# A change to a kernel

A Trainium2 kernel in Tile. Each change is traced through the code before it is run; then its result is given, and at the end why.

## The inputs

From the reference program:

~~~python
D_MODEL = 1024
BATCH = 1
SEQ = 512
DEPTH = 1
MIX_WIDTH = D_MODEL
HEAD_DIM = 64
ATTN_WIDTH = MIX_WIDTH // 2
N_Q_HEADS = ATTN_WIDTH // HEAD_DIM
N_KV_HEADS = 2
KV_GROUP = N_Q_HEADS // N_KV_HEADS
KV_WIDTH = N_KV_HEADS * HEAD_DIM
WINDOW = 128
ATTN_BLOCK = 128
LRU_WIDTH = MIX_WIDTH - ATTN_WIDTH
LRU_BLOCKS = 8
LRU_BLOCK_W = LRU_WIDTH // LRU_BLOCKS
CONV_WIDTH = 4
LRU_C = 8.0
IN_SPLITS = [ATTN_WIDTH, ATTN_WIDTH + KV_WIDTH, ATTN_WIDTH + 2 * KV_WIDTH, ATTN_WIDTH + 2 * KV_WIDTH + LRU_WIDTH]
IN_COLS = ATTN_WIDTH + 2 * KV_WIDTH + 2 * LRU_WIDTH
N_EXPERTS = 32
TOP_K = 4
D_EXPERT = D_MODEL
SWIGLU_LIMIT = 7.0
SWIGLU_ALPHA = 1.702
MOE_BLOCK = 256
EPS = 1e-6
kernel_name = "hymba_griffin_swa_sink_moe_adaln"
_drawn_inputs = setup_inputs
def setup_inputs(seed: int = 0) -> dict:
    key = jax.random.key(seed)
    ks = jax.random.split(key, 26)
    L, D, E, F = DEPTH, D_MODEL, N_EXPERTS, D_EXPERT
    nrm = lambda k, shape, s: jax.random.normal(k, shape, jnp.float32) * s
    a0 = jax.random.uniform(ks[13], (L, LRU_WIDTH), jnp.float32, minval=0.9, maxval=0.999)
    root = a0 ** (1.0 / LRU_C)
    return {
        "x": nrm(ks[0], (BATCH, SEQ, D), 1.0),
        "c": nrm(ks[1], (BATCH, D), 1.0),
        "w_ada": nrm(ks[2], (L, D, 6 * D), 0.5 * D ** -0.5),
        "b_ada": nrm(ks[3], (L, 6 * D), 0.02),
        "g_mix": 1.0 + nrm(ks[4], (L, D), 0.05),
        "w_in": nrm(ks[5], (L, D, IN_COLS), D ** -0.5),
        "conv_w": nrm(ks[6], (L, CONV_WIDTH, LRU_WIDTH), CONV_WIDTH ** -0.5),
        "conv_b": nrm(ks[7], (L, LRU_WIDTH), 0.02),
        "w_rg_a": nrm(ks[8], (L, LRU_BLOCKS, LRU_BLOCK_W, LRU_BLOCK_W), LRU_BLOCK_W ** -0.5),
        "b_rg_a": nrm(ks[9], (L, LRU_BLOCKS, LRU_BLOCK_W), 0.02),
        "w_rg_x": nrm(ks[10], (L, LRU_BLOCKS, LRU_BLOCK_W, LRU_BLOCK_W), LRU_BLOCK_W ** -0.5),
        "b_rg_x": nrm(ks[11], (L, LRU_BLOCKS, LRU_BLOCK_W), 0.02),
        "lru_lambda": jnp.log(root) - jnp.log1p(-root),
        "sinks": nrm(ks[12], (L, N_Q_HEADS), 0.5),
        "g_attn_out": 1.0 + nrm(ks[14], (L, ATTN_WIDTH), 0.05),
        "g_lru_out": 1.0 + nrm(ks[15], (L, LRU_WIDTH), 0.05),
        "w_out": nrm(ks[16], (L, MIX_WIDTH, D), MIX_WIDTH ** -0.5),
        "g_ffn": 1.0 + nrm(ks[17], (L, D), 0.05),
        "w_router": nrm(ks[18], (L, D, E), D ** -0.5),
        "b_router": nrm(ks[19], (L, E), 0.01),
        "w_gu": nrm(ks[20], (L, E, D, 2 * F), D ** -0.5),
        "b_gu": nrm(ks[21], (L, E, 2 * F), 0.02),
        "w_down": nrm(ks[22], (L, E, F, D), F ** -0.5),
        "b_down": nrm(ks[23], (L, E, D), 0.02),
        "g_final": 1.0 + nrm(ks[24], (D,), 0.05),
    }
def setup_inputs(seed=0):
    import zlib
    import numpy as np
    out = dict(_drawn_inputs(seed))
    spreads = {}
    factors = {'b_rg_a': 33.232,
     'b_rg_x': 7.266,
     'sinks': 8.0,
     'b_router': 3.459,
     'b_gu': 8.0,
     'b_down': 8.0}
    for name, (base, spread) in spreads.items():
        noise = np.random.default_rng([zlib.crc32(name.encode()), seed]).standard_normal(out[name].shape)
        drawn = base * np.exp(spread * noise) if base else spread * noise
        out[name] = __import__('jax').numpy.asarray(drawn.astype(out[name].dtype))
    for name, factor in factors.items():
        out[name] = (out[name] * factor).astype(out[name].dtype)
    return out
~~~

## The kernel

This version passes the check below. Parts that the changes do not touch are left out, as marked.

~~~python
from contextlib import ExitStack
import concourse.bass as bass
import concourse.tile as tile
from concourse import mybir
from concourse._compat import with_exitstack
FT = mybir.dt.float32
BF = mybir.dt.bfloat16
FR = mybir.dt.float32r
I32 = mybir.dt.int32
U32 = mybir.dt.uint32
AF = mybir.ActivationFunctionType
OP = mybir.AluOpType
# ... lines 13 to 16 left out
S = 512
D = 1024
NT = 4
KD = 8
HD = 64
NE = 32
# ... lines 23 to 25 left out
NSLOT = 21
DEPTH = 4
EARLY = 6
# ... lines 29 to 32 left out
def block_kernel(ctx, tc, x, c, w_ada, b_ada, g_mix, w_in, conv_w, conv_b, w_rg_a, b_rg_a, w_rg_x,
# ... lines 34 to 36 left out
    V, A, PE, G = nc.vector, nc.scalar, nc.tensor, nc.gpsimd
    MS = bass.MemoryType
    keep = ctx.enter_context(tc.tile_pool(name="keep", bufs=1))
    wk = ctx.enter_context(tc.tile_pool(name="work", bufs=1))
    ring = ctx.enter_context(tc.tile_pool(name="ring", bufs=1))
    dram = ctx.enter_context(tc.tile_pool(name="dram", bufs=1, space=MS.DRAM))
    h2_d = dram.tile([S, D], FT, name="h2_d")
    x1_d = dram.tile([S * 4, 256], FT, name="x1_d")
    mod_d = dram.tile([2, 2 * D], FT, name="mod_d")
    ctx.enter_context(tc.manual_schedule())
    psp = ctx.enter_context(tc.tile_pool(name="psum", bufs=1, space=MS.PSUM))
    pall = psp.tile([128, 8, 512], FT, name="pall")
    turn = {"b": 0, "t": 0, "s": 0}
    def bank():
        turn["b"] = (turn["b"] + 1) % 6
        return pall[:, turn["b"], :]
    def tr():
        turn["t"] ^= 1
        return pall[:, 6 + turn["t"], :]
    def slot(i, name="wc"):
        return ring.tile([128, 2048], FT, name=name, tag=f"r{i}")
    class Carve:
        def __init__(self, i):
            self.t, self.o = slot(i, f"small{i}"), 0
        def tile(self, shape, dt, name=None, **kw):
            n = 1
            for d in shape[1:]:
                n *= d
            w = n if dt != BF else n // 2
            v = self.t[:shape[0], self.o:self.o + w]
            self.o += (w + 7) // 8 * 8
            assert self.o <= 2048, name
            v = v if dt == FT else v.bitcast(dt)
            if len(shape) == 3:
                v = v.rearrange("p (a b) -> p a b", a=shape[1])
            if len(shape) == 4:
                v = v.rearrange("p (a b c) -> p a b c", a=shape[1], b=shape[2])
            return v
    pa, pb, pc, pm = [Carve(i) for i in (17, 18, 19, 20)]
    a4 = [wk.tile([128, D], FT, name=f"a{i}") for i in range(NA4)]
    a4 += [pc.tile([128, D], FT) for i in range(NA4, 7)]
    xg = wk.tile([128, D], FT, name="xg")
    gt1 = wk.tile([128, KD, 128], FT, name="gt1", tag="xT", bufs=1).rearrange("p k n -> p (k n)")
    kT0 = wk.tile([128, 512], FT, name="kT", tag="bg", bufs=1)
    vv = pb.tile([128, 512], FT, name="vv").rearrange("p (t n) -> p t n", t=NT)
    def s2():
        turn["s"] ^= 1
        i = turn["s"]
        return a4[4 + i // 2][:, (i % 2) * 512:(i % 2) * 512 + 512]
# ... lines 86 to 89 left out
    for r0, ap in ((R_C, r128(c)), (R_GMIX, r128(g_mix)), (R_SH, r128(b_ada)[:16])):
        A.dma_start(rows[r0:r0 + ap.shape[0]], ap)
    xs = a4[:4]
    for tb in range(NT):
        nc.sync.dma_start(xs[tb], x[0, tb * 128:(tb + 1) * 128, :])
    def load_ada(g, k, i):
        w = slot(i)
        nc.sync.dma_start(w, w_ada[0, k * 128:(k + 1) * 128, g * 2048:(g + 1) * 2048])
        return w
    def load_cols(i, s):
        w = slot(s).rearrange("p (k n) -> p k n", k=KD)
        nc.sync.dma_start(w, w_in[0, :, i * 256:(i + 1) * 256].rearrange("(k p) n -> p k n", p=128))
        return w
    def load_first(j):
        ws = []
        for h in range(2):
            w = slot(2 + 2 * j + h).rearrange("p (k n) -> p k n", k=KD)
# ... lines 107 to 117 left out
    jp = pb.tile([128, 128], I32, name="jp")
    G.iota(jp, pattern=[[1, 128]], base=0, channel_multiplier=-1)
# ... lines 120 to 122 left out
    G.memset(xg[:, 512:], 0.0)
# ... lines 124 to 126 left out
    wr = pb.tile([128, KD, NE], FT, name="wr")
    brb = pm.tile([128, NE], FT, name="brb")
    btg = keep.tile([128, 768], FT, name="btg")
    def rep_rows(dst, src, off, dims, n=32):
        G.dma_start(dst, bass.AP(tensor=src.tensor, offset=src.offset + off, ap=[[0, n]] + dims))
    for r0, ap in (
# ... lines 133 to 136 left out
        G.dma_start(rows2[r0 - 32:r0 - 32 + ap.shape[0]], ap)
# ... lines 138 to 142 left out
    for nm, src in (("a", w_rg_a), ("x", w_rg_x)):
        G.dma_start(wg[nm], src[0].rearrange("(b two) i j -> (two i) b j", two=2))
# ... lines 145 to 149 left out
    A.activation(xg[:, 0:32], ones, AF.Sqrt)
    cols = pm.tile([128, R_END], FT, name="cols")
    def turn_rows(src, r0, n):
        pt = tr()
        PE.transpose(pt[:, :n], src, ident[:n, :n])
# ... lines 155 to 161 left out
    def rstd_of(dst, ssq, n, w, E=V):
        v = wk.tile([128, w], FT, name="rv", tag=f"rv{w}", bufs=2)
        q = wk.tile([128, w], FT, name="rq", tag=f"rq{w}", bufs=2)
        V.tensor_scalar(v, ssq, 1.0 / n, EPS, op0=OP.mult, op1=OP.add)
        A.activation(q, v, AF.Sqrt)
# ... lines 167 to 170 left out
        E.tensor_mul(dst, q, v)
    ssq = pm.tile([128, NT, 2], FT, name="ssq")
    rs1 = pm.tile([128, NT], FT, name="rs1")
    hts = [slot(i, "hT").rearrange("p (k n) -> p k n", k=4) for i in range(2)]
# ... lines 175 to 177 left out
    def split(h, l, v, E=V):
        A.activation(h, v, AF.Copy)
        E.tensor_tensor(l, v, h, op=OP.subtract)
    def parts(i, sh, sl):
        hi[i], lo[i] = [slot(s, "wp").rearrange("p (k n) -> p k n", k=KD).bitcast(FR) for s in (sh, sl)]
# ... lines 183 to 186 left out
    def split_part(i, k0, k1, E=V):
        split(hi[i][:, k0:k1, :], lo[i][:, k0:k1, :], wi[i][:, k0:k1, :], E)
# ... lines 189 to 194 left out
    def hcol(k, sl=slice(0, S)):
        return hhs[k // 4][:, k % 4, sl], hls[k // 4][:, k % 4, sl]
    mrow0 = [xg[:, i * 256:i * 256 + 256] for i in range(2)]
    mcol0 = pb.tile([128, 2, 2], FT)
    pconv = [pall[:, i, :] for i in range(4)]
    sh1c = pm.tile([128, KD], FT, name="sh1c")
    g1c = pm.tile([128, KD], FT, name="g1c")
# ... lines 202 to 205 left out
    def ada12(g, k0, k1):
        p = tr()
        for k in range(k0, k1):
            for j in range(4):
                PE.matmul(p[32 * j:32 * j + 32], cols[:, R_C + k:R_C + k + 1].to_broadcast([128, 32]),
                          sent[g, k][:, j * 512:j * 512 + 512], start=(k == k0), stop=(k == k1 - 1),
                          tile_position=(0, 32 * j))
        V.tensor_add(mrow[:, g - 1, :], p, mrow[:, g - 1, :])
    def ada0(j):
        p = pall[:, 6 + j % 2, 0:256]
        for k in range(KD):
            for h in range(2):
                g = 2 * h + k % 2
                PE.matmul(p[32 * g:32 * g + 32], cols[:, R_C + k:R_C + k + 1].to_broadcast([128, 32]),
                          wa0[j][h][:, k, :], start=(k < 2), stop=(k >= KD - 2), tile_position=(0, 32 * g))
        A.activation(mrow0[j % 2], p, AF.Copy)
    def scaled(j):
        m = mrow0[j % 2]
        p = pall[:, 6 + j % 2, 256:].rearrange("p (i n) -> p i n", i=2)
# ... lines 225 to 229 left out
        ks = slice(2 * j, 2 * j + 2)
        V.tensor_tensor(sh1c[:, ks], p[:, 0:2], cols[:, R_SH + 2 * j:R_SH + 2 * j + 2], op=OP.add)
        V.tensor_tensor(g1c[:, ks], p[:, 2:4], cols[:, R_SC + 2 * j:R_SC + 2 * j + 2], op=OP.add)
        V.tensor_mul(g1c[:, ks], g1c[:, ks], cols[:, R_GMIX + 2 * j:R_GMIX + 2 * j + 2])
        for k in (2 * j, 2 * j + 1):
            h = hhs[k // 4][:, k % 4, :]
            A.activation(h, hT(k), AF.Identity, scale=g1c[:, k:k + 1], bias=sh1c[:, k:k + 1])
            V.tensor_scalar(hT(k), hT(k), g1c[:, k:k + 1], sh1c[:, k:k + 1], op0=OP.mult, op1=OP.add)
            V.tensor_tensor(hls[k // 4][:, k % 4, :], hT(k), h, op=OP.subtract)
    def recurrent(j, bs):
        for b in bs:
            for k in (2 * j, 2 * j + 1):
                mm3(pconv[b], *wcol(3 + b // 2, k, b % 2 * 128), *hcol(k), k == 0, k == KD - 1)
    pk = pall[:, 4, :]
    pv = pall[:, 5, :]
    def keys_values(j):
        for k in (2 * j, 2 * j + 1):
            mm3(pk, *wcol(2, k, 0), *hcol(k), k == 0, k == KD - 1)
            mm3(pv, *wcol(2, k, 128), *hcol(k), k == 0, k == KD - 1)
    def log_decay():
        V.tensor_scalar(t0, lam, -1.0, None, op0=OP.mult)
        V.tensor_tensor(t0, t0, lam, op=OP.min)
        A.activation(t0, t0, AF.Exp)
# ... lines 253 to 265 left out
    def transposed(dst, src, second=None, nxt=tr):
        for q in range(2):
            p = nxt().rearrange("p (k n) -> p k n", k=4)
            for i in range(4):
                k = 4 * q + i
                PE.transpose(p[:, i, :], src[:, k * 128:(k + 1) * 128], ident)
            if q and second:
                second.tensor_copy(dst(q), p)
            else:
                A.activation(dst(q), p, AF.Copy)
    def halves(q, sh, sl):
        hhs[q], hls[q] = [slot(s, "hp").rearrange("p (k n) -> p k n", k=4).bitcast(FR) for s in (sh, sl)]
    xn = a4[4:7] + [gt1]
    for t0_, t1_ in ((0, 1), (1, 2), (2, 4)):
        for tb in range(t0_, t1_):
            A.activation(xn[tb], xs[tb], AF.Square, accum_out=ssq[:, tb, 0:1])
# ... lines 282 to 284 left out
    for tb in range(NT):
        ts = slice(tb * 128, tb * 128 + 128)
        transposed(lambda q: hts[q][:, :, ts], xn[tb], V, lambda q=[]: q.append(0) or pall[:, (2 * tb + len(q) + 5) % 8, :])
# ... lines 288 to 325 left out
    ident4 = pm.tile([128, NE], FT, name="ident4")
    V.tensor_reduce(ident4, ident.rearrange("p (g e) -> p e g", g=4), axis=AX.X, op=OP.add)
    iota_e = pm.tile([128, NE], FT, name="iota_e")
    G.iota(iota_e, pattern=[[1, NE]], base=0, channel_multiplier=0, allow_small_or_imprecise_dtypes=True)
    tri = pm.tile([128, 128], BF, name="tri")
    V.tensor_scalar(tri, jp, 0, None, op0=OP.is_gt)
    oneb = pm.tile([128, 128], BF, name="oneb")
    V.memset(oneb, 1.0)
    posm = keep.tile([128, NT, NE], FT, name="posm")
    vals = keep.tile([128, NT, NE, 5], BF, name="vals")
    cnt = keep.tile([1, NE], I32, name="cnt")
    slots = keep.tile([128, 256], BF, name="slots")
    G.iota(slots, pattern=[[1, 256]], base=1, channel_multiplier=0,
           allow_small_or_imprecise_dtypes=True)
    rep = keep.tile([128, 128], BF, name="rep")
    repi = a4[4][:, :512].rearrange("p (t n) -> p t n", t=4)
    tmask = keep.tile([128, 4], FT, name="tmask")
    G.iota(repi, pattern=[[32, 4], [0, 4], [1, 32]], base=0, channel_multiplier=-1,
           allow_small_or_imprecise_dtypes=True)
    V.tensor_scalar(repi, repi, 0.0, None, op0=OP.is_equal)
    V.tensor_reduce(tmask, repi[:, :, :32], axis=AX.X, op=OP.add)
    reps = a4[4][:, 512:640]
# ... lines 348 to 353 left out
    G.iota(pcol, pattern=[[0, 1]], base=0, channel_multiplier=4, allow_small_or_imprecise_dtypes=True)
    V.tensor_copy(vals[:, :, :, 0], pcol[:, :, None].to_broadcast([128, NT, NE]))
# ... lines 356 to 374 left out
    G.dma_start(brb, bcast_rows(b_router, NE))
    for j in range(4):
        G.dma_start(btg[32 * j:32 * j + 32, :512].rearrange("e (two n) -> e two n", two=2),
                    b_gu[0].rearrange("e (two j n) -> e two j n", two=2, j=4)[:, :, j, :])
        G.dma_start(btg[32 * j:32 * j + 32, 512:], b_down[0, :, j * 256:(j + 1) * 256])
    for k in range(4, KD):
        send(1, k)
    def proj(col, p=None):
        p = bank() if p is None else p
        for k in range(KD):
            mm3(p, *wcol(col // 256, k, col % 256), *hcol(k), k == 0, k == KD - 1)
        return p
    def t8(i, name):
        return slot(i, name).rearrange("p (b n) -> p b n", b=4)
    xc, va, vi = t8(14, "xc"), t8(6, "va"), t8(7, "vi")
    def conv(b):
# ... lines 391 to 393 left out
        for j in range(3):
            V.scalar_tensor_tensor(xc[:, b, 3 - j:], p[:, :S - 3 + j], cw(j), xc[:, b, 3 - j:],
                                   op0=OP.mult, op1=OP.add)
    def gates(b):
# ... lines 398 to 404 left out
        A.activation(va[:, b, :], pr, AF.Sigmoid, bias=cols[:, R_BA + b:R_BA + b + 1])
        A.activation(vi[:, b, :], pi, AF.Sigmoid, bias=cols[:, R_BX + b:R_BX + b + 1])
# ... lines 407 to 409 left out
    for i in range(4):
        A.activation(kT[i // 2][i % 2 * HD:i % 2 * HD + HD], pk[i // 2 * HD:i // 2 * HD + HD], AF.Copy)
    vT = a4[5][:, :512]
    A.activation(vT, pv, AF.Copy)
# ... lines 414 to 423 left out
    def qproj(m):
        p = proj(m * 128)
        A.activation(qT[:, m, :], p, AF.Copy)
# ... lines 427 to 430 left out
    A.activation(vv, pt, AF.Copy)
# ... lines 432 to 440 left out
    for k in range(6, KD):
        send(2, k)
    for b in range(4):
        A.activation(hl[:, b, :], va[:, b, :], AF.Tanh, scale=ncoef[:, b:b + 1])
        V.tensor_scalar(hl[:, b, :], hl[:, b, :], 0.0, None, op0=OP.max)
    for b in range(4):
        A.activation(hl[:, b, :], hl[:, b, :], AF.Sqrt)
        V.tensor_mul(vi[:, b, :], vi[:, b, :], hl[:, b, :])
    def lru(b):
        A.activation(va[:, b, :], va[:, b, :], AF.Exp, scale=coef[:, b:b + 1])
# ... lines 451 to 458 left out
    g2c, sh2c = [keep.tile([128, KD], FT, name=n) for n in ("g2c", "sh2c")]
    gt2 = keep.tile([128, 256], FT, name="gt2")
    wr2 = pm.tile([128, KD, NE], FT, name="wr2")
# ... lines 462 to 466 left out
    def scores(qb):
        tsl = slice(qb * 128, (qb + 1) * 128)
        k0 = max(qb - 1, 0)
        nk = qb - k0 + 1
        off = 2 - nk
        sc = slot((1, 8)[qb % 2], "sc").rearrange("p (h a n) -> p h a n", h=8, a=2)
        pq = [pall[:, i, :].rearrange("p (i a n) -> p i a n", i=2, a=2) for i in range(4)]
        for g in range(4):
            if g % 2 == 0:
                yield
            for i in range(2):
                sl = slice(i * HD, (i + 1) * HD)
                PE.matmul(pq[g // 2 * 2 + i][:, g % 2, off:, :], qT[sl, g, tsl], kT[g // 2][sl, k0 * 128:(qb + 1) * 128],
# ... lines 480 to 482 left out
        for g in range(4):
            V.scalar_tensor_tensor(sc.rearrange("p (c g i) a n -> p c i g a n", c=2, g=2)[:, g // 2, g % 2, :, off:, :],
                                   pq[g][:, :, off:, :], HD ** -0.5,
                                   rel[:, None, off:, :].to_broadcast([128, 2, nk, 128]),
# ... lines 487 to 493 left out
    def softmax(qb):
        sc, st, off = SC[qb]
        for h in range(8):
            A.activation(sc[:, h, off:, :], sc[:, h, off:, :], AF.Exp, bias=st[:, 0, h:h + 1],
                         accum_out=st[:, 2, h:h + 1])
        A.activation(st[:, 1, :], st[:, 1, :], AF.Exp)
    def probs(qb):
# ... lines 501 to 503 left out
        V.tensor_tensor(sc[:, 0:4, off:, :], sc[:, 0:4, off:, :],
                        st[:, 3, 0:4, None, None].to_broadcast([128, 4, 2 - off, 128]), op=OP.mult)
        for h in range(4, 8):
            G.tensor_scalar(sc[:, h, off:, :], sc[:, h, off:, :], st[:, 3, h:h + 1], 0.0, op0=OP.mult, op1=OP.add)
    def values(qb, fill):
        sc, st, off = SC[qb]
        po_ = pall[:, 5, :]
        pts = {}
        steps = [(c_, a) for c_ in range(2) for a in range(off, 2)]
        for n in range(len(steps) + 1):
            if n < len(steps):
# ... lines 515 to 519 left out
                A.activation(pts[n], pp, AF.Copy)
# ... lines 521 to 528 left out
    def merge(qb, at):
        tsl = slice(qb * 128, (qb + 1) * 128)
        V.tensor_tensor(attnT[:, :, tsl], at, cols[:, R_GA:R_GA + 4, None].to_broadcast([128, 4, 128]),
                        op=OP.mult)
        sq = a4[5][:, 512:].rearrange("p (h n) -> p h n", h=4)
        A.activation(sq, at, AF.Square)
    def merged(qb, E=G):
        tsl = slice(qb * 128, (qb + 1) * 128)
        sq = a4[5][:, 512:].rearrange("p (h n) -> p h n", h=4)
# ... lines 538 to 540 left out
    lsq = a4[6][:, 512:]
    asq = xg[:, 0:512]
    def gelu(b):
# ... lines 544 to 546 left out
        A.activation(t, t, AF.Tanh)
# ... lines 548 to 564 left out
    def router_weights():
        yield
        V.tensor_tensor(wr2, wr, g2c[:, :, None].to_broadcast([128, KD, NE]), op=OP.mult)
        p = tr()
        for k in range(KD):
            if k == 4:
                yield
            PE.matmul(p[:, :NE], sh2c[:, k:k + 1].to_broadcast([128, 128]), wr[:, k, :],
                      start=(k == 0), stop=(k == KD - 1))
        V.tensor_add(brb, p[:, :NE], brb)
        yield
    woh, wol = {}, {}
    def parts_out(i, sh, sl):
        woh[i], wol[i] = [slot(s, "wop").rearrange("p (k n) -> p k n", k=2).bitcast(FR) for s in (sh, sl)]
# ... lines 579 to 584 left out
    def load_out(*which):
        for i in which:
            w = slot((9, 11, 12, 11)[i]).rearrange("p (k n) -> p k n", k=2)
# ... lines 588 to 594 left out
    def gate(m):
        p = pall[:, 4, :]
        for k in range(KD):
            mm3(p, *wcol(5 + m // 2, k, m % 2 * 128), *hcol(k), k == 0, k == KD - 1)
            if k in (1, 3):
                yield
        A.activation(gx, p, AF.Copy)
        A.activation(gts[m % 2], p, AF.Square)
# ... lines 603 to 617 left out
    gx = xg[:, 512:]
    gts = (a4[6][:, :512], a4[5][:, :512])
    def run_all(g):
        for _ in g:
            pass
# ... lines 623 to 627 left out
    run_all(scores(0))
# ... lines 629 to 631 left out
    run_all(scores(1))
# ... lines 633 to 637 left out
    run_all(gate(0))
    def after(qb, at):
        g = gelu(qb)
        softmax(qb + 1)
        next(g)
        merge(qb, at)
        if qb == 1:
            scale_out(1)
        probs(qb + 1)
        run_all(g)
        merged(qb)
    s = skip(scores(2))
    at = values(0, s)
    V.tensor_copy(sh2c, mod_cols(pb, "m2", 1)[1])
    V.tensor_copy(g2c, mod_cols(pb, "m3", 2)[0])
    after(0, at)
    run_all(s)
    run_all(gate(1))
    scale_out(0, G)
    s = skip(scores(3))
    at = values(1, s)
    after(1, at)
    run_all(s)
    parts_out(0, 15, 13)
    split_out(0, 0)
    run_all(gate(2))
# ... lines 664 to 672 left out
    at = values(2, gate_split())
# ... lines 674 to 676 left out
    after(2, at)
    run_all(router_weights())
    load_out(3)
    run_all(g3)
    run_all(gelu(3))
# ... lines 682 to 697 left out
    at = values(3, wout_1())
# ... lines 699 to 703 left out
    for i, sq in enumerate((asq, lsq)):
# ... lines 705 to 711 left out
    lg = pm.tile([128, NT, NE], FT, name="lg")
    tv = pm.tile([128, NT, 8], FT, name="tv")
    tix = pm.tile([128, NT, 8], U32, name="tix")
    sel4 = pm.tile([128, NT, TOPK, NE], FT, name="sel4")
    selb = pm.tile([128, NT, NE], BF, name="selb")
    x1 = xs
    ts_ = slot(8, "ts").rearrange("p (i n) -> p i n", i=4)
    ts_ = [ts_[:, i, :] for i in range(4)]
    turn["t4"] = 0
    h2T = slot(1, "h2T").rearrange("p (b k n) -> p b k n", b=2, k=KD)
    def assemble(tb, i):
        xt = x1[tb]
        for n in range(2):
            nsl = slice(n * 512, (n + 1) * 512)
            V.scalar_tensor_tensor(xt[:, nsl], po[tb, i, n], rsh[:, i, tb:tb + 1], xt[:, nsl],
                                   op0=OP.mult, op1=OP.add)
            if i:
                A.activation(ts_[turn["t4"]], xt[:, nsl], AF.Square, accum_out=ssq[:, tb, n:n + 1])
                turn["t4"] = (turn["t4"] + 1) % 3
    def normed(tb, E=V):
        V.tensor_add(ssq[:, tb, 0:1], ssq[:, tb, 0:1], ssq[:, tb, 1:2])
        rstd_of(rs1[:, tb:tb + 1], ssq[:, tb, 0:1], D, 1, E)
    def scaled_rows(tb):
        h2 = a4[4 + tb % 3]
        A.activation(h2, x1[tb], AF.Copy, scale=rs1[:, tb:tb + 1])
        return h2
    def store(tb):
        G.dma_start(h2_d[tb * 128:(tb + 1) * 128, :], scaled_rows(tb))
    def store_last():
        nc.sync.dma_start(h2_d[384:512, :], h2_last)
        for tb in (2, 3):
            store_x(tb, nc.sync)
    def store_x(tb, E):
        E.dma_start(x1_d.rearrange("(t j) n -> t (j n)", j=4)[tb * 128:(tb + 1) * 128, :], x1[tb])
    def turned(tb):
        xT = h2T[:, tb % 2]
        transposed(lambda q: xT[:, 4 * q:4 * q + 4, :], x1[tb])
    def router(tb):
        xT = h2T[:, tb % 2]
        p = bank() if tb + 1 < NT else pall[:, 3, :]
        for k in range(KD):
            g = k % 4
            PE.matmul(p[32 * g:32 * g + 32, :128], wr2[:, k, :], xT[:, k, :], start=(k < 4), stop=(k >= 4),
                      tile_position=(0, 32 * g))
        lt = ts_[3][:, tb * 128:tb * 128 + 128]
        A.activation(lt, p[:, :128], AF.Copy)
        lgp[tb] = (p[:, 128:128 + NE], lt)
    def summed(tb):
        p, lt = lgp[tb]
        PE.matmul(p, lt, ident4, start=True, stop=True)
        lgp[tb] = p
    lgp = {}
    def choose(tb):
        V.scalar_tensor_tensor(lg[:, tb, :], lgp[tb], rs1[:, tb:tb + 1], brb, op0=OP.mult, op1=OP.add)
        V.max(tv[:, tb, :], lg[:, tb, :])
        V.max_index(tix[:, tb, :], tv[:, tb, :], lg[:, tb, :])
        V.tensor_tensor(sel4[:, tb], iota_e[:, None, :].to_broadcast([128, TOPK, NE]),
                        tix[:, tb, :TOPK, None].to_broadcast([128, TOPK, NE]), op=OP.is_equal)
        V.tensor_reduce(selb[:, tb], sel4[:, tb].rearrange("p k e -> p e k"), axis=AX.X, op=OP.max)
    def place(tb):
        for u in range(tb):
# ... lines 773 to 800 stand in the diff
            wout(3, 0)
    wout(0, 1)
    pp = pall[:, 1, :(NT + 1) * NE].rearrange("p (t e) -> p t e", e=NE)
    pick = xg[:, :512].rearrange("p (t n) -> p t n", t=NT)
    def placed(tb, E=G):
        place(tb)
        V.scalar_tensor_tensor(posm[:, tb], pp[:, tb], 1.0, selb[:, tb], op0=OP.add, op1=OP.mult)
        E.tensor_scalar(pick[:, tb], slots[:, :128], posm[:, tb, 0:1], rs1[:, tb:tb + 1],
                        op0=OP.is_equal, op1=OP.mult)
    def hot(oh, e, c, tb):
        V.tensor_scalar(oh[:, tb], slots, 256.0 * c, posm[:, tb, e:e + 1], op0=OP.add, op1=OP.is_equal)
    def hot_tile(at):
        return at[:, :NT * 128].bitcast(BF).rearrange("p (t n) -> p t n", t=NT)
    px = [pall[:, i, :].rearrange("p (k n) -> p k n", k=4) for i in (4, 2)]
    def picked(tb, *qs):
        for k in [4 * q + i for q in qs or (0, 1) for i in (3, 2, 1, 0)]:
            PE.matmul(px[k // 4][:, k % 4, :], x1[tb][:, k * 128:(k + 1) * 128], pick[:, tb],
                      start=(tb == 0 and k % 4 == 3), stop=(tb == NT - 1 and k % 4 == 0))
    for tb in range(NT - 1):
        wout(tb + 1, 1, (0,))
        if tb:
            router(tb - 1)
        if tb == 2:
            placed(0)
        wout(tb + 1, 1, (1,))
        if tb:
            summed(tb - 1)
        assemble(tb, 1)
        normed(tb)
        if tb == 1:
            choose(0)
        turned(tb)
        if tb < 2:
            store(tb)
            store_x(tb, G)
    router(2)
    assemble(3, 1)
    choose(1)
    picked(0, 1)
    turned(3)
    summed(2)
    placed(1, V)
    normed(3, G)
    picked(0, 0)
    choose(2)
    router(3)
    picked(1, 0)
    summed(3)
    placed(2, V)
    picked(1, 1)
    choose(3)
    h2f = h2T.rearrange("p b k n -> p (b k n)")
    OH = {e: hot_tile(h2f[:, 512 * i:512 * i + 512]) for i, e in enumerate((1, 0, 2))}
    some = [(tb, e) for tb in range(NT) for e in (1, 0, 2)]
# ... lines 855 to 864 left out
    bias(0)
    picked(3)
    V.tensor_copy(cnt, pp[0:1, NT, :])
    hots(8)
    xt_ = new("xT")
    for k in range(KD):
        if k < 4:
            A.activation(xt_[:, k, :], px[k // 4][:, k % 4, :], AF.Identity, scale=g2c[:, k:k + 1], bias=sh2c[:, k:k + 1])
        else:
            V.tensor_scalar(xt_[:, k, :], px[k // 4][:, k % 4, :], g2c[:, k:k + 1], sh2c[:, k:k + 1],
# ... lines 875 to 877 left out
    gsel = pm.tile([128, NT, NE], FT, name="gsel")
    def gates_of():
        V.tensor_tensor(ge, tv[:, :, :TOPK], tv[:, :, 0:1].to_broadcast([128, NT, TOPK]), op=OP.subtract)
        A.activation(ge, ge, AF.Exp)
        V.tensor_reduce(gs, ge, axis=AX.X, op=OP.add)
        V.reciprocal(gs, gs)
        V.tensor_tensor(ge, ge, gs[:, :, None].to_broadcast([128, NT, TOPK]), op=OP.mult)
        V.tensor_tensor(sel4, sel4, ge[:, :, :, None].to_broadcast([128, NT, TOPK, NE]), op=OP.mult)
        V.tensor_reduce(gsel, sel4.rearrange("p t k e -> p t e k"), axis=AX.X, op=OP.add)
        gres = pm.tile([128, NT, NE], FT, name="gres")
        for i in range(3):
            src = gres if i else gsel
            V.tensor_copy(vals[:, :, :, 2 + i], src)
            if i < 2:
                V.tensor_sub(gres, src, vals[:, :, :, 2 + i])
    state = {"i": 0}
    part = lambda i: a4[i].rearrange("p (t n) -> p t n", t=4)
    flat = lambda i: a4[i]
    INFO, XT, GI, XROW = {}, {}, {}, {}
    def prep(e, c, oh, own=None, bk=5, tbs=range(NT)):
        mk = (lambda n: own[n]) if own else new
        for tb in tbs:
            hot(oh, e, c, tb)
        yield
        where(e, c, oh, mk, bk)
        yield
        yield from spots(e, c, mk)
    def spots(e, c, mk):
        p, g1 = INFO[e, c]
        PE.matmul(p[:, 16:56], rep, g1.rearrange("p b t c -> p (b t c)"), start=True, stop=True)
        p2 = p[:, 16:56].rearrange("p (b t c) -> p b t c", b=2, t=4)
        f, si = mk("f"), mk("si")
        V.tensor_copy(f[:, 0], p2[:, :, :, 1])
        V.scalar_tensor_tensor(si, p2[:, :, :, 0], jcol, f[:, 0], op0=OP.add, op1=OP.add)
        V.tensor_copy(f[:, 1], p2[:, :, :, 3])
        V.tensor_tensor(f[:, 1], f[:, 1], p2[:, :, :, 2], op=OP.add)
        V.tensor_tensor(f[:, 1], f[:, 1], p2[:, :, :, 4], op=OP.add)
        INFO[e, c] = (si, f)
        yield
    def where(e, c, oh, mk, bk):
        p = pall[:, bk, 0:56]
        for b in range(2):
            for tb in range(NT):
                PE.matmul(p[:, 5 * b:5 * b + 5], oh[:, tb, 128 * b:128 * b + 128], vals[:, tb, e, :],
                          start=(tb == 0), stop=(tb == NT - 1))
        p3 = p[:, 0:10].rearrange("p (b c) -> p b c", b=2)
        i1 = mk("i1")
        gi = GI[e, c] = mk("gi")
        V.tensor_reduce(i1, p3[:, :, 0:2], axis=AX.X, op=OP.add)
        V.tensor_scalar(gi, i1, 0.25, 1024.0, op0=OP.mult, op1=OP.add)
        g1 = mk("g1")
        V.tensor_tensor(g1, p3[:, :, None, :].to_broadcast([128, 2, 4, 5]),
                        tmask[:, None, :, None].to_broadcast([128, 2, 4, 5]), op=OP.mult)
        INFO[e, c] = (p, g1)
    def gather(e, b, x_, reg=None):
        XROW[e, b] = x_
        def rows(p0, p1):
            G.indirect_dma_start(out=x_[p0:p1], out_offset=None, in_=h2_d,
                                 in_offset=bass.IndirectOffsetOnAxis(
                                     ap=GI[e, b // 2][p0:p1, b % 2:b % 2 + 1], axis=0),
                                 bounds_check=S - 1, oob_is_err=False)
        if reg is None:
            return rows(0, 128)
        with tc.If(reg > 128 * b + 64) as cmp:
            rows(0, 128)
        with cmp.Else():
            with tc.If(reg > 128 * b + 32) as small:
# ... lines 945 to 970 stand in the diff
            nc.sync.dma_start(w.rearrange("p (k n) -> p k n", k=2),
                              w_down[0, e, i * 256:(i + 1) * 256, :].rearrange("(k p) n -> p k n", p=128))
            for h in range(2):
                WD[e].append(w[:, h * D:(h + 1) * D].rearrange("p (j n) -> p j n", j=4))
    pg = lambda b, t: pall[:, 2 + t % 2 if b else t, :]
    pd = lambda t: pall[:, 4 + t % 2, 0:256]
    def xpose(e, b, xT):
        turn_x(e, b, xT)
        scale_x(e, b, xT, 0, 4)
    def scale_x(e, b, xT, k0, k1):
        p = pall[:, 0 if b else 6, :].rearrange("p (k n) -> p k n", k=4)
        for k in range(k0, k1):
            A.activation(xT[:, k, :], p[:, k, :], AF.Identity, scale=g2c[:, k:k + 1], bias=sh2c[:, k:k + 1])
    def turn_x(e, b, xT):
        x_ = XROW[e, b]
        for q in range(2):
            p = pall[:, (0 if b else 6) + q, :].rearrange("p (k n) -> p k n", k=4)
            for i in range(4):
                k = 4 * q + i
                PE.transpose(p[:, i, :], x_[:, k * 128:(k + 1) * 128], ident)
            if q:
                ks = slice(4, 8)
                V.tensor_tensor(xT[:, ks, :], p, g2c[:, ks, None].to_broadcast([128, 4, 128]), op=OP.mult)
# ... lines 994 to 1026 stand in the diff
        A.activation(sg, ga, AF.Sigmoid, scale=1.702)
        V.tensor_scalar(up, up, -7.0, 7.0, op0=OP.max, op1=OP.min)
        V.tensor_tensor(ga, ga, sg, op=OP.mult)
        V.scalar_tensor_tensor(ga, up, 1.0, ga, op0=OP.add, op1=OP.mult)
    def hpose(dst, src, bk, t0, t1, h=0):
        p = pall[:, bk, :].rearrange("p (t c n) -> p t c n", t=2, c=2)[:, h:h + t1 - t0]
        for t in range(t0, t1):
            for c_ in range(2):
                PE.transpose(p[:, t - t0, c_, :], src[:, t, c_ * 128:(c_ + 1) * 128], ident)
        A.activation(dst.rearrange("p t (c n) -> p t c n", c=2)[:, t0:t1], p, AF.Copy)
    def dn(e, ht, t, k0=0, k1=KD):
        w = WD[e]
        h4 = ht.rearrange("p t (c n) -> p t c n", c=2)
        for k in range(k0, k1):
# ... lines 1041 to 1049 stand in the diff
                                  in_=y, in_offset=None, bounds_check=S * 4 - 1, oob_is_err=False,
# ... lines 1051 to 1187 stand in the diff
    for tb in range(NT):
        xo.append(wchunk())
        (nc.sync, A)[tb % 2].dma_start(xo[tb][:, :D], x1_d.rearrange("(t j) n -> t (j n)", j=4)[tb * 128:(tb + 1) * 128, :])
    ss = wk.tile([128, NT], FT, name="ss")
    rs = wk.tile([128, NT], FT, name="rs")
    A.activation(rs, tmask, AF.Sqrt)
    for tb in range(NT):
        A.activation(pall[:, 2 * tb:2 * tb + 2, :].rearrange("p b n -> p (b n)"), xo[tb][:, :D], AF.Square,
                     accum_out=ss[:, tb:tb + 1])
        if tb < 3:
            (V, G, G)[tb].tensor_tensor(xo[tb][:, D:], xo[tb][:, :D], gf[:, :D], op=OP.mult)
        if tb % 2 == 0:
            continue
        rstd_of(rs[:, tb - 1:tb + 1], ss[:, tb - 1:tb + 1], D, 2)
        for u in (tb - 1, tb):
            if u < 3:
                V.tensor_scalar(xo[u][:, D:], xo[u][:, D:], rs[:, u:u + 1], None, op0=OP.mult)
            else:
                V.scalar_tensor_tensor(xo[u][:, D:], xo[u][:, :D], rs[:, u:u + 1], gf[:, :D],
                                       op0=OP.mult, op1=OP.mult)
            nc.sync.dma_start(out[0, u * 128:(u + 1) * 128, :], xo[u][:, D:])
_INS = ['x', 'c', 'w_ada', 'b_ada', 'g_mix', 'w_in', 'conv_w', 'conv_b', 'w_rg_a', 'b_rg_a', 'w_rg_x',
        'b_rg_x', 'lru_lambda', 'sinks', 'g_attn_out', 'g_lru_out', 'w_out', 'g_ffn', 'w_router',
        'b_router', 'w_gu', 'b_gu', 'w_down', 'b_down', 'g_final']
_OUTS = [((1, 512, 1024), 'float32')]
def kernel(**inputs):
    import numpy as _np
    import concourse.bacc as _bacc
    import concourse.tile as _tile
    from concourse import mybir as _mybir
    from concourse.bass_utils import run_bass_kernel_spmd as _run
    nc = _bacc.Bacc("TRN2", target_bir_lowering=False, num_devices=1)
    arrays, args = {}, []
    for name in _INS:
        a = _np.ascontiguousarray(inputs[name])
        arrays[f"in_{name}_dram"] = a
        args.append(nc.dram_tensor(f"in_{name}_dram", a.shape, _mybir.dt.from_np(a.dtype), kind="ExternalInput").ap())
    for i, (shape, dtype) in enumerate(_OUTS):
        dt = _mybir.dt.from_np(_np.dtype(dtype))
        args.append(nc.dram_tensor(f"out_{i}_dram", shape, dt, kind="ExternalOutput").ap())
    with _tile.TileContext(nc) as tc:
        block_kernel(tc, *args)
    r = _run(nc, [arrays], core_ids=[0])
    return r.results[0]["out_0_dram"]
~~~

## The check

Each version is built for the chip and then run in the instruction-level simulator with its race detector on. The run must end, and the outputs must be finite and agree with the reference within bounds. A version can fail by a data race, a semaphore race, a deadlock, NaN or inf, wrong values, a read of memory that it has not written, or a refusal by the build. The simulator fills memory that was never written with NaN and refuses most reads of bytes that still belong to an earlier tile. Tile gives a tile its slot at its first write; tiles of one tag take their slots in the order in which the code first writes them, while other ready work may be reordered; a deadlock over slots is found when the kernel is built.

## Change 1, to the kernel above

~~~diff
--- before.py
+++ after.py
@@ -773,28 +773,25 @@
             PE.matmul(pp[:, tb, :], oneb, selb[:, u, :], start=(u == 0), stop=(u == NT - 1))
         if tb < NT:
             PE.matmul(pp[:, tb, :], tri, selb[:, tb, :], start=(tb == 0), stop=True)
-    KINDS = {"g1": ([128, 2, 4, 5], BF, 4), "i1": ([128, 2], FT, 2), "gi": ([128, 2], I32, 4),
+    KINDS = {"g1": ([128, 2, 4, 5], BF, 3), "i1": ([128, 2], FT, 1), "gi": ([128, 2], I32, 3),
              "f": ([128, 2, 2, 4], FT, 5), "si": ([128, 2, 4], I32, 5),
              "xT": ([128, KD, 128], FT, 1), "bg": ([128, 512], FT, 1)}
-    def new(name):
+    def new(name, tag=None):
         shape, dt, bufs = KINDS[name]
-        return wk.tile(shape, dt, name=name, tag=name, bufs=bufs)
+        return wk.tile(shape, dt, name=name, tag=tag or name, bufs=1 if tag else bufs)
     BIAS = {}
     bd_ = wk.tile([128, 256], FT, name="bd")
     BD = [bd_] * NE
-    def spread(e, p, dst, src, copy=True):
+    def spread(e, p, dst, src):
         for j in range(4):
             PE.matmul(p[32 * j:32 * j + 32], ident[:, 32 * j + e:32 * j + e + 1].to_broadcast([128, 32]),
                       src, start=True, stop=True, tile_position=(0, 32 * j))
-        if copy:
-            A.activation(dst, p, AF.Copy)
-    def bias(e, copy=True):
+        A.activation(dst, p, AF.Copy)
+    def bias(e, bk=5):
         BIAS[e] = new("bg")
-        spread(e, pall[:, 5], BIAS[e], btg[:, :512], copy)
-    def bias_copy(e):
-        A.activation(BIAS[e], pall[:, 5], AF.Copy)
+        spread(e, pall[:, bk], BIAS[e], btg[:, :512])
     def bias2(e):
-        spread(e, pall[:, 1, :256], BD[e], btg[:, 512:])
+        spread(e, pall[:, 5, :256], BD[e], btg[:, 512:])
     for tb in range(NT):
         assemble(tb, 0)
         if tb == 0:
@@ -945,26 +942,26 @@
                 rows(0, 64)
             with small.Else():
                 rows(0, 32)
-    ORDER = (17, 14, 7, 12, 18, 11, 15, 13, 10, 9, 6, 2, 3, 4, 5, 16, 0, 8, 1, 19, 20)
+    ORDER = (17, 14, 7, 12, 18, 11, 15, 13, 10, 9, 6, 2, 3, 4, 5, 16, 0, 8, 1, 20)
     def wchunk():
         state["i"] += 1
-        return slot(ORDER[(state["i"] - 1) % NSLOT])
+        return slot(ORDER[(state["i"] - 1) % len(ORDER)])
     WG, WD = {}, {}
     paces = []
     def paced(w):
         if len(paces) >= DEPTH:
             nc.sync.value_load(paces[-DEPTH].bitcast(I32)[0:1, 0:1])
         paces.append(w)
-    def load(e, k0=0):
+    def load_gu(e, k0=0, k1=KD):
         if k0 == 0:
-            WG[e], WD[e] = [], []
-        for k in range(k0, KD):
-            if e == 1 and k == EARLY and k0 == 0:
-                return
+            WG[e] = []
+        for k in range(k0, k1):
             w = wchunk()
             paced(w)
             nc.sync.dma_start(w, w_gu[0, e, k * 128:(k + 1) * 128, :])
             WG[e].append(w.rearrange("p (two j n) -> p j two n", two=2, j=4))
+    def load_down(e):
+        WD[e] = []
         for i in range(4):
             w = wchunk()
             paced(w)
@@ -994,33 +991,22 @@
                 V.tensor_tensor(xT[:, ks, :], xT[:, ks, :], sh2c[:, ks, None].to_broadcast([128, 4, 128]),
                                 op=OP.add)
         XT[e, b] = xT
-    def nest(r, b, body, after=None, ahead=None):
+    def nest(r, b, body):
         with tc.If(r > 128 * b + 32):
             body(1)
             with tc.If(r > 128 * b + 64):
                 body(2)
                 with tc.If(r > 128 * b + 96):
-                    if ahead:
-                        with tc.If(r > 128 * b + 128) as cmp:
-                            ahead()
-                            body(3)
-                            after()
-                        with cmp.Else():
-                            body(3)
-                    else:
-                        body(3)
-                        if after:
-                            with tc.If(r > 128 * b + 128):
-                                after()
+                    body(3)
     def gu(e, b, t, k0=0, k1=KD):
         xT, w = XT[e, b], WG[e]
         for k in range(k0, k1):
             for j in range(4):
                 PE.matmul(pg(b, t)[32 * j:32 * j + 32], xT[:, k, 32 * t:32 * t + 32], w[k][:, j],
                           start=(k == 0), stop=(k == KD - 1), tile_position=(0, 32 * j))
-    def act(e, b, tiles, t):
+    def act(e, b, h, t):
         bg, p = BIAS[e], pg(b, t)
-        ga, up, sg = (h[:, t] for h in tiles)
+        ga, up, sg = h[:, t], TU[:, t % 2], TU[:, 2 + t % 2]
         V.tensor_tensor(ga, p[:, 0:256], bg[:, 0:256], op=OP.add)
         V.tensor_tensor(up, p[:, 256:512], bg[:, 256:512], op=OP.add)
         V.tensor_scalar(ga, ga, 7.0, None, op0=OP.min)
@@ -1041,9 +1027,9 @@
             for j in range(4):
                 PE.matmul(pd(t)[32 * j:32 * j + 32], h4[:, t, k % 2, 32 * (k // 2):32 * (k // 2) + 32],
                           w[k][:, j], start=(k == 0), stop=(k == KD - 1), tile_position=(0, 32 * j))
-    def put(e, b, y, t):
+    def put(e, b, t):
         si, f = INFO[e, b // 2]
-        y = y[:, t]
+        y = Y[:, t % 2]
         V.tensor_tensor(y, pd(t), BD[e], op=OP.add)
         V.scalar_tensor_tensor(y, y, f[:, 1, b % 2, t:t + 1], gt2, op0=OP.mult, op1=OP.mult)
         st = G.indirect_dma_start(out=x1_d, out_offset=bass.IndirectOffsetOnAxis(ap=si[:, b % 2, t:t + 1], axis=0),
@@ -1051,137 +1037,111 @@
                                   compute_op=OP.add)
         tc.declare_no_dep(st.ins, group=f"sc{e}", reason="an expert's slots have rows of their own")
         tc.add_to_no_dep_group(f"sc{e}", st.ins)
-    GA, HB = {b: part(i) for b, i in enumerate((0, 4, 3, 3))}, {b: part(i) for b, i in enumerate((0, 4, 1, 2))}
-    TU = (part(1), part(2))
-    T3 = (part(2), bd_[:, None, :].to_broadcast([128, 4, 256]))
-    def gate_up(e, r, own, between):
-        h0 = part(0)
-        def tile(b, tmp=TU):
-            def body(t):
-                gu(e, b, t, 0 if b else 4)
-                act(e, b, (GA[b],) + tmp, t)
-            return body
-        def second():
-            xpose(e, 1, XT[e, 0])
-            gu(e, 1, 0)
+    H = [part(0), part(2)]
+    TU, Y = part(1), part(3)
+    GA = {b: part(3 + b) for b in (1, 2, 3)}
+    T_HOT = flat(3)[:, 512:]
+    def gate_up(e, r, between):
+        def tile(t):
+            gu(e, 0, t)
+            act(e, 0, H[e % 2], t)
+        ks = (0, 2, 6, 8) if e else (0, 7, 8, 8)
+        for i in range(3):
+            gu(e, 0, 0, ks[i], ks[i + 1])
+            if i < 2:
+                between()
+        act(e, 0, H[e % 2], 0)
+        nest(r, 0, tile)
+    def down(e, r):
+        def tile(t):
+            dn(e, H[e % 2], t)
+            put(e, 0, t)
+        tile(0)
+        nest(r, 0, tile)
+        def sums(b):
+            def tile(t):
+                dn(e, GA[b], t)
+                put(e, b, t)
+            tile(0)
+            nest(r, b, tile)
+        with tc.If(r > 128):
+            blocks(r, sums)
+    def blocks(r, body):
+        body(1)
+        with tc.If(r > 256):
+            body(2)
+            with tc.If(r > 384):
+                body(3)
+    def further(e, r):
+        own = {n: new(n, n + "x") for n in ("g1", "i1", "gi", "f", "si")}
+        def products(b):
+            def tile(t):
+                gu(e, b, t)
+                act(e, b, GA[b], t)
+            xpose(e, b, XT[e, 0])
+            tile(0)
+            nest(r, b, tile)
+        def turned(b):
+            hpose(GA[b], GA[b], 0, 0, 2)
+            hpose(GA[b], GA[b], 1, 2, 4)
+        with tc.If(r > 128):
             with tc.If(r > 256):
-                run_all(prep(e, 1, hot_tile(a4[2]), own, 1))
-                gather(e, 2, a4[3])
-            act(e, 1, (GA[1],) + TU, 0)
-            nest(r, 1, tile(1))
-            with tc.If(r > 256):
-                xpose(e, 2, XT[e, 0])
-                gu(e, 2, 0)
-                turned(1)
-                act(e, 2, (GA[2],) + TU, 0)
-                nest(r, 2, tile(2))
-                with tc.If(r > 384):
-                    turned(2)
-                    gather(e, 3, a4[3])
-                    xpose(e, 3, XT[e, 0])
-                    gu(e, 3, 0)
-                    act(e, 3, (GA[3],) + T3, 0)
-                    nest(r, 3, tile(3, T3))
-                turned_last(r)
-        k1 = 4 if e else 8
-        def first():
-            gu(e, 0, 0, k1, 8)
-            act(e, 0, (h0,) + TU, 0)
-        gu(e, 0, 0, 0, k1 - 1)
-        between()
-        gu(e, 0, 0, k1 - 1, k1)
-        between()
-        with tc.If(r > 32) as cmp:
-            gu(e, 0, 1, 0, 4)
-            with tc.If(r > 64):
-                gu(e, 0, 2, 0, 4)
-                with tc.If(r > 96):
-                    gu(e, 0, 3, 0, 4)
-            first()
-            tile(0)(1)
-            with tc.If(r > 64):
-                tile(0)(2)
-                with tc.If(r > 96):
-                    tile(0)(3)
-                    with tc.If(r > 128):
-                        second()
-        with cmp.Else():
-            first()
-    def turned(b):
-        hpose(HB[b], GA[b], 0, 0, 2)
-        hpose(HB[b], GA[b], 1, 2, 4)
-    def turned_last(r):
-        with tc.If(r > 384) as cmp:
-            turned(3)
-        with cmp.Else():
-            turned(2)
-    def turned_second(r):
-        with tc.If(r <= 256):
-            turned(1)
-    def down(e, r):
-        def tile(b):
-            def body(t):
-                dn(e, HB[b], t)
-                put(e, b, part(3), t)
-            return body
-        def block(b):
-            tile(b)(0)
-            nest(r, b, tile(b), (lambda: block(b + 1)) if b < 3 else None)
-        nest(r, 0, tile(0), lambda: block(1), lambda: turned_second(r))
-    load(0)
-    load(1)
+                run_all(prep(e, 1, hot_tile(T_HOT), own, 1))
+                gather(e, 2, flat(5))
+                gather(e, 3, flat(6))
+            blocks(r, products)
+            blocks(r, turned)
+    load_gu(0)
+    load_gu(1, 0, EARLY)
     store_last()
     XT[0, 0] = xt_
     count = lambda e: nc.values_load(cnt[0:1, e:e + 1], engines=WORKERS, min_val=0, max_val=S)
     rn = count(0)
+    rp = None
+    def second_rows(e):
+        with tc.If(G.value_load(cnt[0:1, e:e + 1], min_val=0, max_val=S) > 128):
+            gather(e, 1, flat(4))
     for e in range(NE):
-        if e and e + 1 < NE:
-            load(e + 1)
-        own = {n: new(n) for n in ("g1", "i1", "gi", "f", "si")}
         r = rn
-        def second_rows():
-            with tc.If(G.value_load(cnt[0:1, e:e + 1], min_val=0, max_val=S) > 128):
-                gather(e, 1, a4[3])
         if e:
-            second_rows()
-        prs = [prep(e + 2, 0, hot_tile(a4[4]))] if e + 2 < NE else []
+            if e + 1 < NE:
+                gather(e + 1, 0, xg, G.value_load(cnt[0:1, e + 1:e + 2], min_val=0, max_val=S))
+        prs = [prep(e + 2, 0, hot_tile(T_HOT))] if e + 2 < NE else []
         if e == 0:
             prs = [prep(u, 0, OH[u], None, bk, ()) for u, bk in ((1, 5), (0, 7), (2, 4))]
         for pr in prs:
             next(pr)
         if e == 0:
             gates_of()
-        h0 = part(0)
         def between():
             for pr in prs:
                 next(pr, None)
             if e == 0 and (1, 0) not in XROW:
                 gather(1, 0, xg)
-                second_rows()
+                second_rows(0)
                 nc.sync.value_load(xg.bitcast(I32)[0:1, 0:1])
-                load(1, EARLY)
-        gate_up(e, r, own, between)
+                load_gu(1, EARLY)
+        gate_up(e, r, between)
         for pr in prs:
             run_all(pr)
         if e + 1 < NE:
-            turn_x(e + 1, 0, xt_)
-            scale_x(e + 1, 0, xt_, 0, 2)
-            bias(e + 1, False)
-        hpose(h0, h0, 4, 0, 1)
+            rn = count(e + 1)
+        if e:
+            down(e - 1, rp)
+            second_rows(e)
+        bias2(e)
+        further(e, r)
+        load_down(e)
+        if e + 2 < NE:
+            load_gu(e + 2)
         if e + 1 < NE:
-            bias_copy(e + 1)
-            scale_x(e + 1, 0, xt_, 2, 4)
-        bias2(e)
-        if e + 1 < NE:
-            rn = count(e + 1)
-        if e + 2 < NE:
-            gather(e + 2, 0, xg, G.value_load(cnt[0:1, e + 2:e + 3], min_val=0, max_val=S))
-        dn(e, h0, 0, 0, 4)
-        hpose(h0, h0, 0, 1, 3)
-        hpose(h0, h0, 1, 3, 4, 1)
-        dn(e, h0, 0, 4, 8)
-        put(e, 0, part(3), 0)
-        down(e, r)
+            turn_x(e + 1, 0, new("xT"))
+            scale_x(e + 1, 0, XT[e + 1, 0], 0, 4)
+            bias(e + 1, 4)
+        hpose(H[e % 2], H[e % 2], 2, 0, 2)
+        hpose(H[e % 2], H[e % 2], 3, 2, 4)
+        rp = r
+    down(NE - 1, rp)
     gf = wchunk()
     nc.sync.dma_start(gf[:, :D], bcast_rows(g_final, D))
     xo = []
~~~

### Trace

1. Hunks in order.
   - `KINDS`: `g1` 4→3, `i1` 2→1, `gi` 4→3. `new` takes a `tag` and then uses one buffer.
   - `bias` gains `bk` and always copies. `bias2` moves from bank 1 to bank 5.
   - `ORDER` loses slot 19 and has 20 entries. `load` splits into `load_gu` (8 chunks) and `load_down` (4).
   - `nest` is simplified. `act` takes `h` and uses `TU`. `put` uses `Y`.
   - `H`, `TU`, `Y`, `GA` and `T_HOT` are laid over `a4[0..6]`. `gate_up` and `down` are rewritten, and `further` is new.
   - The main loop runs `down(e - 1, rp)` after `gate_up(e)`, with a fresh `xT` tile per expert.

2. Slot 19. `pc` is `Carve(19)`, and `a4 += [pc.tile([128, D], FT) for i in range(NA4, 7)]` holds at most two such tiles in 2048 columns. So `a4[5]` and `a4[6]` can lie there, and they are now live through the loop. With 19 out of `ORDER`, no weight chunk asks for that slot, so no slot wait arises there.

3. Weight ring, first trips.
   - `load_gu(0)` takes indices 0..7, `load_gu(1, 0, EARLY)` 8..13, and `load_gu(1, EARLY)` 14, 15. `load_down(0)` takes 16..19 (slots 0, 8, 1, 20), and `load_gu(2)` takes 0..7.
   - Indices 0..7 held `WG[0]`, last read in `further(0)`, which is written before `load_gu(2)`.
   - At e=1, `load_down(1)` takes 8..11 (`WG[1][0..3]`, finished). `load_gu(3)` takes 12..19: `WG[1][4..7]` and `WD[0]`, the latter read by `down(0)` earlier in that trip.
   - At e=2, `load_down(2)` takes 0..3 and `load_gu(4)` 4..11, over `WG[2][4..7]` and `WD[1]`. `down(1)` has gone before.

4. Weight ring, end. 384 chunks are used and 384 mod 20 = 4, so `gf` takes index 4 and `xo` 5..8. These held `WD[29]` and `WG[31][0]`, both done before `down(NE - 1, rp)` ends. `paces[-DEPTH]` looks back 4 chunks of 20, so its tile is still current. Slot 20 first comes up after `gates_of`, the last printed reader of `pm`. Slot 1 (`OH`) comes after the three `where` calls.

5. Do the lowered `gi` counts deadlock? At e=0, `where` writes gi for experts 1, 0, 2: three tiles. `second_rows(0)` then reads gi(0) for the last time. At e=1, `between` runs `where` for expert 3 inside `gate_up(1)`, while `second_rows(1)`, later, still reads gi(1). Live tiles: 1, 2, 3, which is exactly three. Expert 3 needs the slot of gi(0), which is free, though gi(1) is the older write. Slots come from a free pool, so gi(0)'s slot serves. A strict rotation would hang here. In steady state e, e+1, e+2 are live; gi(4) can take the slot of gi(1), gi(5) that of gi(2).

6. The other tags.
   - `g1`: three tiles are live at e=0 between the two `between` calls, and three are allowed.
   - `i1`: written and then read by `gi` within one `where`, so one buffer serves in sequence.
   - `f` and `si`: at trip e the tiles of e-1, e, e+1, e+2 are live, four of five.
   - The `x` tags: INFO[e, 1] is written in `further(e)` and last read in `down(e)` at trip e+1, before `further(e+1)`.

7. Generator steps. `prep` yields after the hots, after `where`, and in `spots`. The initial `next` runs the hots, and the two `between` calls run `where` and `spots`. For e=0, ks (0, 7, 8, 8) leaves an empty third `gu`, and `stop` falls at k=7 in the second. GI[1, 0] and GI[0, 0] both exist before `gather(1, 0, xg)` and `second_rows(0)`.

8. Does the deferred `down` see its operands overwritten? `H[e % 2]` alternates `a4[0]` and `a4[2]`, so gate_up(e) leaves the other for down(e-1). `bias2(e)` rewrites `bd_` only after `down(e - 1, rp)`. `GA[1]` is `a4[4]`, which `second_rows(e)` refills after that same `down`. Within `products(b)`, `xpose` has transposed the gathered rows before `act` writes `GA[b]` over them. `gather(e, 2, flat(5))` and `gather(e, 3, flat(6))` also follow down(e-1). No operand is lost.

9. `Y = part(3)` is used only as `Y[:, t % 2]`, columns 0..511. `T_HOT` is columns 512..1023, and `hot_tile` takes exactly 512 words, giving [128, 4, 256] in bf16. They are disjoint. `TU` indices t%2 and 2+t%2 stay inside four quarters.

10. Unwritten reads: `hpose(H[e % 2], H[e % 2], 2, 0, 2)` and `hpose(H[e % 2], H[e % 2], 3, 2, 4)` transpose all four quarters even if r ≤ 32. `a4[0]` and `a4[2]` were filled by the x loads, and `xn = a4[4:7] + [gt1]` names the others as working rows. `a4[4]` and `a4[5]` also receive full rows from `scaled_rows`. Rows skipped as out of bounds therefore hold finite values of the same tile. The lines that fill all of `a4[6]` are partly left out.

11. PSUM. `gu(e, 0, 0)` accumulates in bank 0 while `where` and `spots` use bank 5 (5, 7, 4 at e=0). The Trainium skill's PSUM page says a first matmul clears bits of its own bank only, so the open group survives. In `further`, `prep` uses bank 1, `pg` banks 2 and 3, and `turn_x` and `hpose` banks 0 and 1, one after another. `bias` on bank 4 and `bias2` on bank 5 follow `pd`. Cross-engine uses of one bank are serialized by Tile's tracking of `pall`.

12. `xT` and `bg`: `new("xT")` and `bias(e + 1, 4)` come after `further(e)`, the last reader of XT[e, 0] and BIAS[e]; one buffer is enough. `xg` is refilled at the top of trip e, after `turn_x(e, 0, ...)` in trip e-1 read it.

13. Space: five new small tags against three dropped buffers. Padded to 32 bytes, that is 96+32+32+64+32 = 256 added and 96+32+32 = 160 removed, so growth is 96 bytes per partition. The total cannot be formed because tiles are left out. Three count registers (rp, r, rn) stay live rather than two.

14. Weighing: no certain fault was found. The riskiest new access is gi(3) written while gi(1) is live, closed by `second_rows(0)` having finished with gi(0). The 96 bytes of growth is a smaller risk. The forecast is that the version should pass.

Verdict before the run: it passes the check (chance of passing: 77 in 100).

### Result

The version passed the check. It also gave the right result on a Trainium2 chip.

## Why change 1 passed

A near version deadlocked:

~~~text
DeadlockException: Deadlock detected!
Tile wc_3682 (needed by I-3685, InstDMACopy from kernel.py::968) is waiting for a slot of tag 'r10' of pool 'ring' (bufs=1); all of that tag's slots are held by wc_1853.
If the tiles on a line above must be live at the same time, raise bufs= for their tag or give some of them another tag.
  line 1188, in kernel: with _tile.TileContext(nc) as tc:
~~~

From that version to this one (the hunks that bear on the fault; 3 others are left out):

~~~diff
--- before.py
+++ after.py
@@ -1059,14 +1059,20 @@
         tile(0)
         nest(r, 0, tile)
-    def further(e, r, own):
-        def blocks(body):
-            body(1)
-            with tc.If(r > 256):
-                body(2)
-                with tc.If(r > 384):
-                    body(3)
-        def tiles(b, body):
-            body(0)
-            nest(r, b, body)
+        def sums(b):
+            def tile(t):
+                dn(e, GA[b], t)
+                put(e, b, t)
+            tile(0)
+            nest(r, b, tile)
+        with tc.If(r > 128):
+            blocks(r, sums)
+    def blocks(r, body):
+        body(1)
+        with tc.If(r > 256):
+            body(2)
+            with tc.If(r > 384):
+                body(3)
+    def further(e, r):
+        own = {n: new(n, n + "x") for n in ("g1", "i1", "gi", "f", "si")}
         def products(b):
             def tile(t):
@@ -1074,13 +1080,9 @@
                 act(e, b, GA[b], t)
             xpose(e, b, XT[e, 0])
-            tiles(b, tile)
+            tile(0)
+            nest(r, b, tile)
         def turned(b):
             hpose(GA[b], GA[b], 0, 0, 2)
             hpose(GA[b], GA[b], 1, 2, 4)
-        def sums(b):
-            def tile(t):
-                dn(e, GA[b], t)
-                put(e, b, t)
-            tiles(b, tile)
         with tc.If(r > 128):
             with tc.If(r > 256):
@@ -1088,7 +1090,6 @@
                 gather(e, 2, flat(5))
                 gather(e, 3, flat(6))
-            blocks(products)
-            blocks(turned)
-            blocks(sums)
+            blocks(r, products)
+            blocks(r, turned)
     load_gu(0)
     load_gu(1, 0, EARLY)
@@ -1130,6 +1129,8 @@
         if e:
             down(e - 1, rp)
+            second_rows(e)
+        bias2(e)
+        further(e, r)
         load_down(e)
-        further(e, r, own)
         if e + 2 < NE:
             load_gu(e + 2)
~~~

The place most likely to break is the weight ring, where each tag has one buffer. At e=1, `load_down(1)` takes `ORDER` indices 8 to 11, whose slots held `WG[1][0..3]`. `further(1, r)` still reads those weights through `gu(e, b, t)`. The order `further(e, r)` then `load_down(e)` keeps it right: every reader of `WG[e]` is written before the tile that needs its slot.

The near version had `load_down(e)` first and `further(e, r, own)` after, because its `blocks(sums)` inside `further` needed `WD[e]`. Its message fits. Tag `r10` is `ORDER[8]`, and kernel.py::968 is, by the diff's line count, the `w_down` DMA in `load_down`. So wc_3682 is likely `WD[1][0]` and wc_1853 likely `WG[1][0]`. The new tile waited for a release that depended on readers written later. `load_down(0)` escaped, taking indices 16 to 19, unused by any earlier expert chunk.

This version moves `sums` into `down(e, r)`, run one trip later, so `further` no longer needs `WD[e]` and can go first. The deciding rule comes from the code (one slot per tag) and the message ("all of that tag's slots are held"). The build finds such a deadlock, so the near version gave no program for a chip.

The trace in hindsight. Step 3 decided it: it placed `load_down(1)` on indices 8..11 over `WG[1][0..3]`. Its word "finished" is true, but no line was quoted for it; that line is `further(e, r)` standing before `load_down(e)`. Step 14 named gi(3) as riskiest instead of this ring order. The recounts hold: 20 entries, 384 mod 20 = 4, and 256 − 160 = 96 bytes. Step 5's free-pool reading was partly a guess; the pass settles that three `gi` buffers suffice. The pass in the simulator, which fills memory that was never written with NaN, settles the doubt in step 10, where the lines filling `a4[6]` are left out, for the tested inputs. Step 13 could form no space total; the build accepted it.

To carry over. When a change moves loads or defers readers in a ring of one-buffer tags, compute which old tile each new load displaces, and check that every reader of that tile is written before the load, or can run without it and anything queued behind it (a `tc.If` block is scheduled as one unit).
